# A change to a kernel

A Trainium2 kernel in raw Bass. Each change is traced through the code before it is run; then its result is given, and at the end why.

## The inputs

From the reference program:

~~~python
D_MODEL = 1024
BATCH = 1
SEQ = 512
DEPTH = 2
HEAD_DIM = 64
N_HEADS = D_MODEL // HEAD_DIM
SB_HEADS = N_HEADS // 2
NSA_HEADS = N_HEADS - SB_HEADS
NSA_KV_GROUPS = 2
FOX_HEADS = N_HEADS
CMP_LEN = 32
CMP_STRIDE = 16
SEL_LEN = 64
SEL_TOP = 16
WINDOW = 512
N_BRANCH = 3
Q_BLOCK = 128
ROPE_THETA = 500000.0
ROT_DIM = HEAD_DIM // 4
D_FF = 256 * ((8 * D_MODEL // 3 + 255) // 256)
CONV_WIDTH = 3
NORM_EPS = 1e-6
N_EVEN = (DEPTH + 1) // 2
N_ODD = DEPTH // 2
SB_W = SB_HEADS * HEAD_DIM
NSA_QW = NSA_HEADS * HEAD_DIM
NSA_KVW = NSA_KV_GROUPS * HEAD_DIM
EVEN_SPLITS = (SB_W, SB_W, SB_W, NSA_QW) + (NSA_KVW,) * 6 + (NSA_HEADS * N_BRANCH,)
EVEN_IN = sum(EVEN_SPLITS)
FOX_W = FOX_HEADS * HEAD_DIM
ODD_SPLITS = (FOX_W, FOX_W, FOX_W, FOX_HEADS)
ODD_IN = sum(ODD_SPLITS)
DEPTH_2 = 1
CTX_LEN = 256
GRID_W = 64
NA_HEADS = 8
NA_WIDTH = NA_HEADS * HEAD_DIM
NA_WIN_ROWS = 8
NA_WIN_COLS = 16
GM_GROUPS = 8
GM_CHUNK = 128
GM_WIDTH = D_MODEL // 2
PEER_HEADS = 8
EPS = 1e-6
def setup_inputs(seed=0):
    out = dict(first_inputs(seed))
    for name, value in second_inputs(seed + 1).items():
        if name != "x":
            out[name + "_2"] = value
    return out
def setup_inputs(seed=0):
    import zlib
    import numpy as np
    out = dict(_drawn_inputs(seed))
    spreads = {}
    factors = {'attn_norm': 2.957,
     'ev_cmp_pos_k': 8.0,
     'ffn_conv_b': 3.838,
     'final_norm': 2.691,
     'ctx_2': 6.579,
     'c_ctx_2': 4.355,
     'ada_b_2': 3.747,
     'norm1_g_2': 8.0,
     'norm2_g_2': 192.842,
     'na_rpb_2': 200.0,
     'gm_ln_g_2': 64.0,
     'gm_bs_2': 34.594,
     'w_proj_a_2': 2.861,
     'final_g_2': 178.181}
    for name, (base, spread) in spreads.items():
        noise = np.random.default_rng([zlib.crc32(name.encode()), seed]).standard_normal(out[name].shape)
        drawn = base * np.exp(spread * noise) if base else spread * noise
        out[name] = jnp.asarray(drawn.astype(out[name].dtype))
    for name, factor in factors.items():
        out[name] = (out[name] * factor).astype(out[name].dtype)
    return out
~~~

## The kernel

This version passes the check below. Parts that the changes do not touch are left out, as marked.

~~~python
import itertools
from contextlib import ExitStack
import numpy as np
import concourse.bass as bass
from concourse import mybir
F32 = mybir.dt.float32
F32R = mybir.dt.float32r
U32 = mybir.dt.uint32
ALU = mybir.AluOpType
ACT = mybir.ActivationFunctionType
AX = mybir.AxisListType
P = 128
D = 1024
KT = D // P
# ... lines 15 to 28 left out
HK = 128
# ... lines 30 to 36 left out
G_TOK = 32
TD = T - P
G_BATCH = TD // G_TOK
PEER_GROUPS = 16
AHEAD = 6
FILLS = {n: a for a, n in enumerate((0, 2, 3, 5, 6, 8))}
SCALE = 0.125
# ... lines 44 to 67 left out
    def next(self, *event):
        self.n += self.step
        if event:
            self.marks[event] = self.n
        return self.sem, self.step
    def mark(self, *event):
        self.marks[event] = self.n
    def here(self):
        return self.sem, self.n
    def at(self, *event):
        return self.sem, self.known[event] if self.known else 1
class Bank:
    def __init__(self, table, signals):
        self.known, self.signals, self.marks = table.get("taken", {}), signals, {}
    def taken(self, u, signal):
        self.marks[u] = (signal.name, signal.n)
    def at(self, u):
        name, n = self.known.get(u, ("act_done", 1))
        return self.signals[name].sem, n
def program(nc, io, table):
    top = ExitStack()
    te, ve, sc, gp, sy = nc.tensor, nc.vector, nc.scalar, nc.gpsimd, nc.sync
# ... lines 90 to 95 left out
    w_hi_made, w_lo_made, w_used = signal("weights_hi"), signal("weights_lo"), signal("weights_used")
    bank_of = Bank(table, signals)
    def sb(stack, name, shape, dt=F32):
        return stack.enter_context(nc.sbuf_tensor(name, shape, dt))
    bank = [top.enter_context(nc.psum_tensor(f"bank{b}", [P, 512], F32)) for b in range(8)]
    lin = bank[0:2]
# ... lines 102 to 140 left out
    def fetch_weights(U):
        for u in U:
            src, s = units[u], raw_slot[u]
            if raw_before[u] is not None:
                sy.wait_ge(*w_lo_made.at(raw_before[u]))
            sy.dma_start(w_raw[s][:, 0:width(u)], io[src][fetched[src]]).then_inc(*w_in[s].next(u))
            fetched[src] += 1
    def take(n, fetch=True):
        a = taken_units[0]
        taken_units[0] += n
        U = list(range(a, a + n))
        if fetch:
            fetch_weights(U)
        return U
    def width(u):
        return FFH * P if units[u] == "w11" else D
    def split_hi(u):
        if u < n_units:
            s, n = u % 2, width(u)
            sc.wait_ge(*w_in[raw_slot[u]].at(u))
            if u >= 2:
                sc.wait_ge(*w_used.at(u - 2))
            sc.activation(w_hi[s][:, 0:n], w_raw[raw_slot[u]][:, 0:n], ACT.Copy).then_inc(*w_hi_made.next(u))
    def split_lo(u):
        if u < n_units:
            s, n = u % 2, width(u)
            ve.wait_ge(*w_hi_made.at(u))
            ve.tensor_tensor(w_lo[s][:, 0:n], w_raw[raw_slot[u]][:, 0:n], w_hi[s][:, 0:n], ALU.subtract).then_inc(*w_lo_made.next(u))
# ... lines 169 to 173 left out
    def unit(u, groups, ready=None):
        s = u % 2
        te.wait_ge(*w_hi_made.at(u))
        if u >= 2:
            te.wait_ge(*bank_of.at(u - 2))
        step = 0
        for low in (False, True):
            if low:
                te.wait_ge(*w_lo_made.at(u))
            for out, blocks in groups:
                for k, (w, hi, lo) in enumerate(blocks):
# ... lines 185 to 187 left out
                    for wt, moving in (((wl, hi),) if low else ((wh, hi), (wh, lo))):
                        m = te.matmul(out, wt, moving, start=(not low and k == 0 and moving is hi), stop=(low and k == len(blocks) - 1))
                        step += 1
                        if low and out is groups[-1][0] and k == len(blocks) - 1:
                            m.then_inc(*w_used.next(u))
                        if step % 3 == 0:
                            yield
    def run(steps, n=1 << 30):
        for _ in range(n):
            if next(steps, "ended") == "ended":
                break
# ... lines 199 to 209 left out
    def loaded(name):
        return signal(name, 16)
# ... lines 212 to 261 left out
    def rstd_scalar(name):
# ... lines 263 to 265 left out
        sc.activation(ny[:, :], t_bank[1][:, :], ACT.Copy).then_inc(*act.next(name, "rstd"))
# ... lines 267 to 350 left out
    def twin_norm(name, ctx_name, before, squares, cx, hc_hi, hc_lo):
# ... lines 352 to 379 left out
        def scalar():
# ... lines 381 to 385 left out
            sc.activation(ny[:, :], s_bank[1][:, :], ACT.Copy).then_inc(*act.next("final", "rstd"))
# ... lines 387 to 425 left out
    def out_scalar(name, U, then=None, gain=None):
# ... lines 427 to 433 left out
    def out_vector(name, U, then=None, gain=None, by=None, beside=None):
        for n, u in enumerate(U):
# ... lines 436 to 438 left out
            ve.wait_ge(*w_used.at(u))
            if by is None:
                ve.tensor_tensor(x[:, n, :], lin[u % 2][:, :], x[:, n, :], ALU.add).then_inc(*dve.next(name, "x", n))
            else:
                ve.scalar_tensor_tensor(x[:, n, :], lin[u % 2][:, :], by(n), x[:, n, :], ALU.mult, ALU.add).then_inc(*dve.next(name, "x", n))
# ... lines 444 to 446 left out
    def out_proj(name, before, hi, lo, then, gain=None, by=None):
        U = take(KT)
# ... lines 449 to 487 left out
    def nsa(norm_name, st, o_hi, o_lo):
        names = ("gates", "k_cmp", "v_cmp", "k_sel", "k_win", "v_sel", "v_win")
        U, UQ = dict(zip(names, take(7))), take(4)
# ... lines 491 to 590 left out
        def first_vector():
            def take_made(name):
                u = U[name]
                ve.wait_ge(*w_used.at(u))
                n = 24 if name == "gates" else P
                scaled(made[name][:, :], lin[u % 2][0:n, :], n).then_inc(*dve.next("made", name))
# ... lines 597 to 639 left out
            ve.wait_ge(*w_used.at(UQ[0]))
# ... lines 641 to 644 left out
        slots = 4 * TT * 3
# ... lines 646 to 700 left out
        def scalar():
            after(sc, "nsa projections")
            for g in range(slots + 3):
                m, b, p, i, w = place(g)
                if 2 <= g < slots + 2:
                    m2, b2, p2, i2, w2 = place(g - 2)
                    for hh in range(2):
# ... lines 708 to 711 left out
                        sc.activation(PT[hh][b2][0:n, 0:(w2 + P - 1) // P, :], t_bank[hh][0:n, 0:max(w2, P)].rearrange("p (j q) -> p j q", q=P),
                                      ACT.Copy).then_inc(*act.next("nsa moved", hh, g - 2))
# ... lines 714 to 721 left out
                if g >= 3 and (g - 3) % 12 == 11:
                    p2 = (g - 3) // 12
                    sc.wait_ge(*pe.at("nsa sums", 1, g - 3))
                    sc.activation(o_hi[:, 4 + p2, :], o_banks[p2 % 2][:, :], ACT.Copy).then_inc(*act.next("nsa out", p2))
        def vector():
            ve.wait_ge(*pool.at("masks"))
            for g in range(slots + 3):
# ... lines 729 to 751 left out
                if g < slots:
                    if p < 3 and g % 12 == 2:
                        split_lo(UQ[p + 1] + 1)
                    if p < 3 and g % 12 == 9:
                        ve.wait_ge(*w_used.at(UQ[p + 1]))
# ... lines 757 to 781 left out
    def pair_scalar(U, buffers, s, name, p):
# ... lines 783 to 789 left out
        turned(v[s][:, :, :], lin[U[2] % 2], TT).then_inc(*act.next(name, "ready", p))
        bank_of.taken(U[2], act)
    def pair_tensor(U, buffers, name, p):
# ... lines 793 to 796 left out
        turn(vT, lin[U[2] % 2], TT).then_inc(*pe.next(name, "v turned", p))
        yield
    def pair_vector(U, buffers, s, name, p, gain=None, flip=False):
        q, k, v, vT = buffers
        for n, dst in enumerate((q[s], k[s], vT)):
# ... lines 802 to 804 left out
            ve.wait_ge(*w_used.at(U[n]))
            to = dst[:, ::-1] if flip and n else dst[:, :]
            if n == 0 and gain is not None:
                ve.scalar_tensor_tensor(dst[:, :], lin[U[n] % 2][:, :], gain, ny[:, :], ALU.mult, ALU.mult).then_inc(*dve.next(name, "q", p))
            else:
                scaled(to, lin[U[n] % 2][:, :]).then_inc(*dve.next(name, "qkv"[n], p))
# ... lines 811 to 813 left out
    def stick(before, st, o_hi, o_lo):
        U = [take(3) for _ in range(4)]
# ... lines 816 to 828 left out
        def tensor():
            after(te, before)
            run(pair_tensor(U[0], buffers, "sb", 0))
            for m in range(steps + 2):
# ... lines 833 to 835 left out
                if i == 0:
                    more = pair_tensor(U[p + 1], buffers, "sb", p + 1) if p < 3 else iter(())
# ... lines 838 to 867 left out
        def scalar():
# ... lines 869 to 872 left out
            for m in range(steps + 2):
# ... lines 874 to 876 left out
                if i == 0:
                    more = pair_scalar(U[p + 1], buffers, (p + 1) % 2, "sb", p + 1) if p < 3 else iter(())
# ... lines 879 to 889 left out
                if m >= 2:
                    for hh in range(2):
                        sc.wait_ge(*pe.at("sb turned", hh, m - 2))
                        sc.activation(PT[hh][m % 2][:, 0:i2 + 1, :], t_bank[hh][:, 0:(i2 + 1) * P].rearrange("p (j q) -> p j q", q=P),
                                      ACT.Copy).then_inc(*act.next("sb moved", hh, m - 2))
# ... lines 895 to 906 left out
                if m >= 2 and i2 == TT - 1:
                    sc.wait_ge(*pe.at("sb sums", 1, m - 2))
                    sc.activation(o_hi[:, p2, :], o_banks[p2 % 2][:, :], ACT.Copy).then_inc(*act.next("sb out", p2))
        def vector():
# ... lines 911 to 915 left out
            for m in range(steps + 2):
# ... lines 917 to 919 left out
                if i == 0:
                    more = pair_vector(U[p + 1], buffers, (p + 1) % 2, "sb", p + 1, flip=True) if p < 3 else iter(())
# ... lines 922 to 952 left out
    def modulation(layer, before, st):
        RING = 4
# ... lines 955 to 995 left out
    def ffn(layer, norm_name, before, st, then, gain=None):
# ... lines 997 to 1015 left out
        def scalar():
            for half, (U, V) in enumerate(halves):
                for f in range(FFH):
# ... lines 1019 to 1033 left out
                    sc.activation(g_hi[:, f, :], gf[:, :], ACT.Copy).then_inc(*act.next(name, "g hi", half, f))
# ... lines 1035 to 1047 left out
        def vector():
            products = products_vector()
            for half, (U, V) in enumerate(halves):
                for f in range(FFH):
# ... lines 1052 to 1062 left out
                    ve.wait_ge(*w_used.at(ua))
                    ve.wait_ge(*dve.here())
                    scaled(a_in[:, 2:T + 2], lin[ua % 2][:, :]).then_inc(*dve.next(name, "a", half, f))
# ... lines 1066 to 1076 left out
                    ve.wait_ge(*w_used.at(ub))
                    scaled(bn[:, :], lin[ub % 2][:, :]).then_inc(*dve.next(name, "b", half, f))
# ... lines 1079 to 1109 left out
    def fox(norm_name, before, st, o_hi, o_lo):
        uf = take(1)[0]
        U = [take(3) for _ in range(8)]
# ... lines 1113 to 1131 left out
        def tensor():
# ... lines 1133 to 1136 left out
            turn(vT, lin[U[0][2] % 2], TT).then_inc(*pe.next("fx", "v turned", 0))
            for m in range(steps + 1):
                p, i = divmod(m, TT)
                kw = (i + 1) * P
                if i == 0:
                    more = pair_tensor(U[p + 1], buffers, "fx", p + 1) if p < 7 else iter(())
# ... lines 1143 to 1174 left out
        def scalar():
# ... lines 1176 to 1190 left out
            turned(v[0][:, :, :], lin[U[0][2] % 2], TT).then_inc(*act.next("fx", "ready", 0))
            bank_of.taken(U[0][2], act)
            for m in range(steps + 1):
                p, i = divmod(m, TT)
                kw = (i + 1) * P
                if i == 0:
                    more = pair_scalar(U[p + 1], buffers, (p + 1) % 2, "fx", p + 1) if p < 7 else iter(())
                if m:
                    p2, i2 = divmod(m - 1, TT)
                    for hh in range(2):
                        sc.wait_ge(*pe.at("fx turned", hh, m - 1))
                        sc.activation(PT[hh][(m - 1) % 2][:, 0:i2 + 1, :], t_bank[hh][:, 0:(i2 + 1) * P].rearrange("p (j q) -> p j q", q=P),
                                      ACT.Copy).then_inc(*act.next("fx moved", hh, m - 1))
# ... lines 1204 to 1211 left out
                if m and i == 0:
                    sc.wait_ge(*pe.at("fx sums", 1, m - 1))
                    sc.activation(o_hi[:, p2, :], o_banks[p2 % 2][:, :], ACT.Copy).then_inc(*act.next("fx out", p2))
        def vector():
# ... lines 1216 to 1220 left out
            ve.wait_ge(*w_used.at(uf))
            scaled(z[:, :], lin[uf % 2][:, :]).then_inc(*dve.next("fx f"))
            bank_of.taken(uf, dve)
            ve.wait_ge(*w_used.at(U[0][0]))
            ve.scalar_tensor_tensor(q[0][:, :], lin[U[0][0] % 2][:, :], -SCALE, ny[:, :], ALU.mult, ALU.mult).then_inc(*dve.next("fx", "q", 0))
# ... lines 1226 to 1237 left out
            ve.wait_ge(*w_used.at(U[0][1]))
            scaled(k[0][:, :], lin[U[0][1] % 2][:, :]).then_inc(*dve.next("fx", "k", 0))
            bank_of.taken(U[0][1], dve)
            split_lo(U[0][2] + 1)
            ve.wait_ge(*w_used.at(U[0][2]))
            scaled(vT[:, :], lin[U[0][2] % 2][:, :]).then_inc(*dve.next("fx", "v", 0))
# ... lines 1244 to 1246 left out
            for m in range(steps + 1):
                p, i = divmod(m, TT)
                kw = (i + 1) * P
                if i == 0:
                    more = pair_vector(U[p + 1], buffers, (p + 1) % 2, "fx", p + 1, -SCALE) if p < 7 else iter(())
# ... lines 1252 to 1286 left out
    def neighbour(norm_name, before, st, y_hi, y_lo, hc_hi, hc_lo):
        U = [take(3) for _ in range(4)]
# ... lines 1289 to 1308 left out
        def pair_tensor_ctx(p):
# ... lines 1310 to 1322 left out
            turn(vT, lin[U[p][2] % 2], TT).then_inc(*pe.next("na v turned", p))
# ... lines 1324 to 1326 left out
        def pair_scalar_ctx(p):
# ... lines 1328 to 1331 left out
            for n, dst in enumerate((q[s][:, :], k[s][:, local], vT[:, local])):
# ... lines 1333 to 1337 left out
                sc.wait_ge(*w_used.at(u))
                sc.activation(dst.rearrange("p (c r) -> p c r", c=DH), by_column(lin[u % 2][:, :]), ACT.Copy,
                              scale=1.0 if n else -SCALE).then_inc(*act.next("na", "qkv"[n], p))
                if n:
                    sc.activation((k[s] if n == 1 else vT)[:, NA_CTX:], x_bank[:, (n - 1) * CTX:n * CTX], ACT.Copy).then_inc(*act.next("na ctx", n, p))
# ... lines 1343 to 1346 left out
            turned(v[s][:, 0:TT, :], lin[U[p][2] % 2], TT).then_inc(*act.next())
# ... lines 1348 to 1356 left out
        def tensor():
            run(pair_tensor_ctx(0))
            for m in range(steps + 1):
                p, i = divmod(m, TT)
                if i == 0:
                    more = pair_tensor_ctx(p + 1) if p < 3 else iter(())
# ... lines 1363 to 1391 left out
        def scalar():
# ... lines 1393 to 1396 left out
            for m in range(steps + 1):
                p, i = divmod(m, TT)
                if i == 0:
                    more = pair_scalar_ctx(p + 1) if p < 3 else iter(())
# ... lines 1401 to 1415 left out
                if m and i == 0:
                    p2 = p - 1
                    sc.wait_ge(*pe.at("na sums", 1, m - 1))
                    sc.activation(y_hi[:, p2, :].rearrange("p (r c) -> p r c", c=DH), by_row(o_bank[:, :]), ACT.Copy).then_inc(*act.next("na out", p2))
        def vector():
            after(ve, before)
            run(pair_vector_ctx(0))
            for m in range(steps + 1):
                p, i = divmod(m, TT)
                if i == 0:
                    more = pair_vector_ctx(p + 1) if p < 3 else iter(())
# ... lines 1427 to 1469 left out
    def gating(before, st, y_hi, y_lo):
        V, U = take(CT), take(CT)
# ... lines 1472 to 1512 left out
        def scalar():
# ... lines 1514 to 1517 left out
            for k, u in enumerate(V):
                split_hi(u + 1)
                sc.wait_ge(*w_used.at(u))
                sc.activation(gv[:, k, :], lin[u % 2][:, :], ACT.Gelu_apprx_tanh).then_inc(*act.next("gv", k))
                bank_of.taken(u, act)
            def gelu_u(k):
                u = U[k]
                split_hi(u + 1)
                sc.wait_ge(*w_used.at(u))
                sc.activation(gu[:, k, :], lin[u % 2][:, :], ACT.Gelu_apprx_tanh).then_inc(*act.next("gu", k))
# ... lines 1528 to 1536 left out
            sc.wait_ge(*w_used.at(U[2]))
            sc.activation(gu[:, 2, :], lin[U[2] % 2][:, :], ACT.Gelu_apprx_tanh).then_inc(*act.next("gu", 2))
# ... lines 1539 to 1542 left out
            for n in range(TT):
                sc.wait_ge(*pe.at("gv turned", n))
                sc.activation(vn[:, n, :], t_bank[n % 2][:, :], ACT.Copy).then_inc(*act.next("vn", n))
            for k in range(CT):
                sc.wait_ge(*dve.at("gm mixed", k))
                sc.activation(y_hi[:, k, :], mix[k % 2][:, :], ACT.Copy).then_inc(*act.next("gm hi", k))
        def vector():
# ... lines 1550 to 1558 left out
            split_lo(U[1] + 1)
            split_lo(U[2] + 1)
# ... lines 1561 to 1566 left out
            split_lo(U[3] + 1)
# ... lines 1568 to 1582 left out
    def merge(before, st, a_hi, a_lo, b_hi, b_lo, m_hi, m_lo):
        U = [take(3) for _ in range(KT)]
# ... lines 1585 to 1587 left out
        def tensor():
            after(te, before)
            for n, (ua, ub, uc) in enumerate(U):
# ... lines 1591 to 1594 left out
                run(unit(uc, [(lin[uc % 2][:, :], [(k, a_hi[:, k, :], a_lo[:, k, :]) for k in range(CT)]),
                              (x_bank[:, :], [(CT + k, b_hi[:, k, :], b_lo[:, k, :]) for k in range(CT)])]))
        def scalar():
            after(sc, before)
            sc.preload_act_table_set("sigmoid_and_others")
            for n, (ua, ub, uc) in enumerate(U):
                for name, u, dst in (("ga", ua, ga), ("gb", ub, gb)):
                    split_hi(u + 1)
                    sc.wait_ge(*w_used.at(u))
                    if n:
                        sc.wait_ge(*dve.at("merged", n - 1))
                    sc.activation(dst[:, :], lin[u % 2][:, :], ACT.Sigmoid).then_inc(*act.next(name, n))
                    bank_of.taken(u, act)
                split_hi(uc + 1)
                sc.wait_ge(*dve.at("merged", n))
                sc.activation(m_hi[:, n, :], mm[:, :], ACT.Copy).then_inc(*act.next("m hi", n))
        def vector():
            after(ve, before)
            for n, (ua, ub, uc) in enumerate(U):
                for u in (ua, ub, uc):
                    split_lo(u + 1)
                ve.wait_ge(*w_used.at(uc))
                ve.wait_ge(*act.at("gb", n))
                ve.tensor_tensor(ga[:, :], lin[uc % 2][:, :], ga[:, :], ALU.mult).then_inc(*dve.next("merge a", n))
                bank_of.taken(uc, dve)
# ... lines 1620 to 1628 left out
    u_dram = nc.dram_tensor("hidden_ahead", (AHEAD * H8, P, TD), F32).ap()
    g_dram = nc.dram_tensor("expert_weights", (G_BATCH, P, HK, G_TOK), F32).ap()
    u_out = [signal(f"u_out{b}", 16) for b in range(2)]
    g_out = [signal(f"g_out{b}", 16) for b in range(2)]
    dense = slice(P, T)
    hd_blocks = [(k, h_hi[:, k, dense], h_lo[:, k, dense]) for k in range(KT)]
    def hd_unit(u):
        return unit(u, [(lin[u % 2][:, 0:TD], hd_blocks)])
    def ahead_scalar(U, stage, first):
        for n, u in enumerate(U, first):
            b = n % 2
            split_hi(u + 1)
            yield
            sc.wait_ge(*w_used.at(u))
            if n >= 2:
                sc.wait_ge(*u_out[b].at(n - 2))
            sc.activation(stage[b][:, :], lin[u % 2][:, 0:TD], ACT.Copy).then_inc(*act.next("ahead", n))
            bank_of.taken(u, act)
            sc.wait_ge(*act.here())
            sc.dma_start(u_dram[n], stage[b][:, :]).then_inc(*u_out[b].next(n))
# ... lines 1649 to 1662 left out
    def keys(before, st, vals, index, work):
        U = take(16)
# ... lines 1665 to 1667 left out
        keys_in = loaded("keys_in")
# ... lines 1669 to 1681 left out
        def scalar():
            after(sc, before)
            sc.dma_start(keysT[:, :, :], io["keys"]).then_inc(*keys_in.next("in"))
            for j in range(17):
                if j < 16:
                    u = U[j]
                    split_hi(u + 1)
                    sc.wait_ge(*w_used.at(u))
                    if j >= 2:
                        sc.wait_ge(*pe.at("key scores", j - 2))
                    sc.activation(qT[j % 2][:, :], lin[u % 2][:, :], ACT.Copy).then_inc(*act.next("query", j))
                    bank_of.taken(u, act)
                if j:
# ... lines 1695 to 1698 left out
                    sc.activation(ps[b][:, :, :], t_bank[b][:, :].rearrange("p (n k) -> p n k", n=TT), ACT.Copy).then_inc(*act.next("key scores", j - 1))
# ... lines 1700 to 1719 left out
    def combine(before, st, vals, index, work, stage, gT, iT, jT, less_g, less_i, own_h, own_g, own_e, first_rows):
        U = take(32)
# ... lines 1722 to 1736 left out
        slot16_in = loaded("slot16_in")
        def turn_res(i):
            te.wait_ge(*dve.at("slots", i))
            if i >= 2:
                te.wait_ge(*act.at("slots", i - 1))
            for n in range(3):
                m = te.transpose(t_bank[0][:, n * P:(n + 1) * P], res[i % 2][:, n, :], ident[:, :])
            m.then_inc(*pe.next("slots", i))
        def tensor():
            after(te, before)
            for n, u in enumerate(U):
                run(hd_unit(u))
# ... lines 1749 to 1757 left out
        def take_res(i):
            sc.wait_ge(*pe.at("slots", i))
            for n, dst, scale in ((0, gT, 1.0), (1, iT, 1.0), (2, jT, 1.0), (0, less_g, -1.0), (1, less_i, -1.0)):
                sc.activation(dst[:, (i - 1) * P:i * P], t_bank[0][:, n * P:(n + 1) * P], ACT.Copy, scale=scale).then_inc(*act.next("slots", i))
        def scalar():
# ... lines 1763 to 1765 left out
            more = ahead_scalar(U, stage, 0)
# ... lines 1767 to 1769 left out
            run(more, 14)
            sc.wait_ge(*pe.at("whole h"))
            for half in range(2):
                sc.activation(own_h[:, half * KT // 2:(half + 1) * KT // 2, :], o_banks[half][:, :].rearrange("p (k c) -> p k c", c=P), ACT.Copy).then_inc(*act.next("own h"))
            exp(0)
            run(more, 16)
            exp(1)
            run(more, 16)
            exp(2)
            run(more)
# ... lines 1780 to 1783 left out
        def vector():
# ... lines 1785 to 1787 left out
            def finish(i):
# ... lines 1789 to 1797 left out
                ve.tensor_reduce(r[:, 2, :], o3[1], AX.X, ALU.add).then_inc(*dve.next("slots", i))
                ve.wait_ge(*dve.here())
                if i == 0:
                    ve.scalar_tensor_tensor(own_f[:, :], r[:, 1, :], float(P), r[:, 2, :], ALU.mult, ALU.add).then_inc(*dve.next())
                    ve.wait_ge(*dve.here())
                    ve.tensor_copy(own_e[:, :], own_f[:, :]).then_inc(*dve.next("own e"))
                    ve.tensor_copy(own_g[:, :], r[:, 0, :]).then_inc(*dve.next("own g"))
                    ve.wait_ge(*dve.here())
            o3 = [o[:, :, :, :].rearrange("p h k a -> p (h k) a") for o in oh]
            for i in range(TT):
# ... lines 1808 to 1825 left out
                for n, (at, by) in enumerate(((32, -8.0), (48, -4.0), (64, -3.0))):
# ... lines 1827 to 1841 left out
                if i == 3:
                    ve.wait_ge(*pe.at("slots", 1))
# ... lines 1844 to 1862 left out
                        o = oh[1][:, heads, :, :]
                        gp.wait_ge(*dve.at("places", 1, i))
                        gp.tensor_tensor(o, o, idxf[:, heads, 1, :].unsqueeze(2).to_broadcast([P, 4, K16, K16]), ALU.mult).then_inc(*pool.next("picked", i))
        tensor()
        scalar()
        vector()
# ... lines 1869 to 1875 stand in the diff
        B = [sb(st, f"oneB{b}", [P, 4, P]) for b in range(HOLD)]
        G = [sb(st, f"G{b}", [P, HK, G_TOK]) for b in range(2)]
        away = [sb(st, f"away{b}", [P, P]) for b in range(2)]
        iota_in = loaded("iota_in")
        banks = s_bank + t_bank
        groups = TD // 4
# ... lines 1882 to 1889 stand in the diff
                if s >= 4:
                    te.wait_ge(*act.at("G", s - 4))
# ... lines 1892 to 1898 stand in the diff
            more = ahead_scalar(U, stage, 32)
            sc.wait_ge(*iota_in.at("in"))
            def last_one(s):
                if s < groups:
                    t = 4 * s + 3
                    if s >= HOLD:
# ... lines 1905 to 1907 left out
                    sc.activation(away[s % 2][:, :], iota[:, :], ACT.Abs, bias=less_i[:, t:t + 1]).then_inc(*act.next())
                    sc.wait_ge(*act.here())
                    sc.activation(A[s % HOLD][:, 3, :], away[s % 2][:, :], ACT.Relu, scale=less_g[:, t:t + 1],
                                  bias=gT[:, t:t + 1]).then_inc(*act.next("last one A", s))
            for s in range(3):
                last_one(s)
# ... lines 1914 to 1920 stand in the diff
                last_one(s + 3)
                sc.wait_ge(*pe.at("G", s))
                sc.activation(G[half][:, :, grp * 4:grp * 4 + 4], banks[s % 4][:, :].rearrange("p (t i) -> p i t", t=4),
                              ACT.Copy).then_inc(*act.next("G", s))
                if grp == G_TOK // 4 - 1:
                    sc.wait_ge(*act.here())
                    sc.dma_start(g_dram[batch], G[half][:, :, :]).then_inc(*g_out[half].next(batch))
            run(more)
        def vector():
            after(ve, before)
            ve.wait_ge(*iota_in.at("in"))
            for s in range(groups):
                if s >= HOLD:
                    ve.wait_ge(*pe.at("G", s - HOLD))
                for n in range(3):
                    t = 4 * s + n
                    ve.tensor_scalar(A[s % HOLD][:, n, :], iota[:, :], iT[:, t:t + 1], gT[:, t:t + 1], ALU.is_equal, ALU.mult).then_inc(*dve.next("one A", s))
                if s % 2 == 0:
                    ve.tensor_tensor(B[s % HOLD][:, :, :], iota[:, :].unsqueeze(1).to_broadcast([P, 4, P]),
# ... lines 1940 to 1947 stand in the diff
            gp.wait_ge(*iota_in.at("in"))
            for s in range(1, groups, 2):
                if s >= HOLD:
                    gp.wait_ge(*pe.at("G", s - HOLD))
                for n in range(4):
                    t = 4 * s + n
                    gp.tensor_scalar(B[s % HOLD][:, n, :], iota[:, :], jT[:, t:t + 1], None, ALU.is_equal).then_inc(*pool.next("one B", s))
        tensor()
        scalar()
# ... lines 1957 to 1962 stand in the diff
        n = 0
        for c in range(SLOTS // CHUNK + 1):
            for kind, chunk in (("u", c), ("v", c - 1)):
                if 0 <= chunk < SLOTS // CHUNK:
                    for slot in range(chunk * CHUNK, (chunk + 1) * CHUNK):
                        yield n, kind, slot
                        n += 1
    def fetch_row(ring, own_e, n, kind, slot):
        if n >= RING:
            gp.wait_ge(*dve.at("own row", n - RING))
        gp.indirect_dma_start(ring[n % RING][:, :], None, io["u_rows" if kind == "u" else "v_rows"],
                              bass.IndirectOffsetOnAxis(ap=own_e[:, slot:slot + 1], axis=0)).then_inc(*rows_in[n % RING].next(n))
    def first_rows(ring, own_e):
# ... lines 1976 to 1982 stand in the diff
            if n in FILLS:
                ahead.append(take(KT, False))
        Gin = sb(st, "Gin", [P, G_BATCH, H8, G_TOK])
# ... lines 1986 to 1991 stand in the diff
        g_in = [loaded(f"G_in{half}") for half in range(2)]
        quarter_in = [loaded(f"ahead_in{s}") for s in range(2)]
        fetches = 2 * SLOTS
        room, start = [], 5
        for n in range(len(whole)):
# ... lines 1997 to 2001 left out
        def fetch_g(g, half, last):
            if last is not None:
                sy.wait_ge(*dve.at("weighted", last, KT // 2 * half + KT // 2 - 1))
            i = slice(KT // 2 * half, KT // 2 * (half + 1))
            sy.dma_start(Gin[:, :, i, :].rearrange("p b i t -> p b (i t)"),
                         g_dram[:, :, g * H8 + i.start:g * H8 + i.stop, :].rearrange("b p i t -> p b (i t)")).then_inc(*g_in[half].next(g))
        def fetch_ahead(a, q):
            if a < AHEAD:
                if q >= 2:
                    sy.wait_ge(*act.at("gelu", a, 2 * q - 3))
                elif a:
                    sy.wait_ge(*act.at("gelu", a - 1, 2 * q + 5))
                at = a * KT + 2 * q
                sy.dma_start(quarters[q % 2][:, :, :], u_dram[at:at + 2, :, :].rearrange("u p t -> p u t")).then_inc(*quarter_in[q % 2].next(a, q))
        def out_units(V, g, hi, lo):
            blocks = [(k, hi[:, k, :], lo[:, k, :]) for k in range(KT)]
            for n, u in enumerate(V):
                run(unit(u, [(lin[u % 2][:, 0:TD], blocks)], (lambda k: dve.at("e", g, k)) if n == 0 else None))
                if g == PEER_GROUPS - 1 and n == 0:
                    te.wait_ge(*dve.at("own row", fetches - 1))
                    for k in range(KT):
                        m = te.transpose(s_bank[k // 4][:, k % 4 * P:(k % 4 + 1) * P], own_y[:, k, :], ident[:, :])
# ... lines 2024 to 2029 stand in the diff
                out_units(V, g, *e_parts[0])
                if n in FILLS:
                    out_units(ahead[FILLS[n]], FILLS[n], *e_parts[1])
        order = []
        def gelu(g, j, src):
# ... lines 2035 to 2038 left out
        def hidden_hi(g, j, hi):
            sc.wait_ge(*dve.at("weighted", g, j))
            sc.activation(hi[:, j, :], af[j % 2], ACT.Copy).then_inc(*act.next("e hi", g, j))
        def hidden_lo(g, j, hi, lo, own, n):
# ... lines 2043 to 2047 left out
            run(own, n)
            ve.wait_ge(*act.at("e hi", g, j))
            ve.tensor_tensor(lo[:, j, :], f, hi[:, j, :], ALU.subtract).then_inc(*dve.next("e", g, j))
        def fill_scalar(a, j):
            if j == 0 and a:
                sc.wait_ge(*w_used.at(ahead[a - 1][KT - 1]))
            if j % 2 == 0:
                sc.wait_ge(*quarter_in[j // 2 % 2].at(a, j // 2))
            gelu(a, j, quarters[j // 2 % 2][:, j % 2, :])
            hidden_hi(a, j, e_parts[1][0])
        def own_scalar():
            for n, kind, slot in own_rows():
                if kind == "u" and slot % CHUNK == CHUNK - 1:
                    now = slice(slot + 1 - CHUNK, slot + 1)
                    sc.wait_ge(*dve.at("own row", n))
                    sc.activation(own_w[:, now], own_a[:, now], ACT.Gelu_apprx_tanh).then_inc(*act.next("own gelu", slot))
                yield
        def own_vector():
            for n, kind, slot in own_rows():
                row = ring[n % RING][:, :].rearrange("p (k c) -> p k c", c=P)
                if kind == "v" and slot % CHUNK == 0:
                    now = slice(slot, slot + CHUNK)
                    ve.wait_ge(*act.at("own gelu", slot + CHUNK - 1))
                    ve.tensor_tensor(own_w[:, now], own_w[:, now], own_g[:, now], ALU.mult).then_inc(*dve.next())
                    ve.wait_ge(*dve.here())
                ve.wait_ge(*rows_in[n % RING].at(n))
                if kind == "u":
                    ve.scalar_tensor_tensor(row, row, 1.0, own_h[:, :, :], ALU.mult, ALU.mult,
                                            accum_out=own_a[:, slot:slot + 1]).then_inc(*dve.next("own row", n))
                elif slot == 0:
                    ve.tensor_scalar(own_y, row, own_w[:, 0:1], None, ALU.mult).then_inc(*dve.next("own row", n))
                else:
                    ve.wait_ge(*dve.at("own sum", slot - 1))
                    ve.scalar_tensor_tensor(own_y, row, own_w[:, slot:slot + 1], own_y, ALU.mult, ALU.add).then_inc(*dve.next("own row", n))
                if kind == "v":
                    dve.mark("own sum", slot)
                yield
# ... lines 2085 to 2090 stand in the diff
            def own_rows_done():
                run(own, used_by(done - 1) - used_by(done - 2))
            for i, (g, U, V) in enumerate(whole):
                for j, u in enumerate(U):
                    split_hi(u + 1)
                    sc.wait_ge(*w_used.at(u))
                    gelu(g, j, lin[u % 2][:, 0:TD])
                    bank_of.taken(u, act)
# ... lines 2099 to 2101 left out
                for n, u in enumerate(V):
                    split_hi(u + 1)
# ... lines 2104 to 2112 left out
                if i in FILLS:
                    for u in ahead[FILLS[i]]:
                        split_hi(u + 1)
                        own_rows_done()
                        done += 1
        def add_out(n, u, g):
            ve.wait_ge(*w_used.at(u))
            ve.scalar_tensor_tensor(x[:, n, dense], lin[u % 2][:, 0:TD], mod[:, 5 * KT + n, 0:1], x[:, n, dense], ALU.mult, ALU.add).then_inc(*dve.next("peer", "x", g, n))
            bank_of.taken(u, dve)
        def add_own():
            ve.wait_ge(*pe.at("own y"))
            for n in range(KT):
                ve.scalar_tensor_tensor(x[:, n, 0:P], s_bank[n // 4][:, n % 4 * P:(n % 4 + 1) * P], mod[:, 5 * KT + n, 0:1], x[:, n, 0:P],
# ... lines 2126 to 2131 stand in the diff
                for j, u in enumerate(U):
                    split_lo(u + 1)
                    if i == 0 and j == 0:
                        run(own, start)
                    hidden_lo(g, j, *e_parts[0], own, used_by(done) - used_by(done - 1))
                    done += 1
                for n, u in enumerate(V):
                    split_lo(u + 1)
                    if i in FILLS:
                        hidden_lo(FILLS[i], n, *e_parts[1], own, used_by(done) - used_by(done - 1))
                    else:
                        run(own, used_by(done) - used_by(done - 1))
# ... lines 2144 to 2148 left out
                if i in FILLS:
                    for n, u in enumerate(ahead[FILLS[i]]):
                        split_lo(u + 1)
                        run(own, used_by(done) - used_by(done - 1))
                        done += 1
                        add_out(n, u, FILLS[i])
        def sync():
# ... lines 2156 to 2166 stand in the diff
                if i:
                    fetch_weights(U)
                fetch_weights(V[:2])
                if i in FILLS:
                    a = FILLS[i]
                    fetch_g(a, 0, g)
# ... lines 2173 to 2177 left out
                    fetch_weights(ahead[a][:1])
                    fetch_g(g + 1, 0, a)
                    fetch_weights(ahead[a][1:2])
                    fetch_ahead(a + 1, 0)
                    fetch_weights(ahead[a][2:4])
                    fetch_ahead(a + 1, 1)
                    fetch_g(g + 1, 1, a)
                    fetch_weights(ahead[a][4:])
# ... lines 2186 to 2192 left out
        def gpsimd():
            rows = itertools.islice(own_rows(), RING, None)
            for n, kind, slot in rows:
                fetch_row(ring, own_e, n, kind, slot)
            after(gp, before)
            gp.wait_ge(*pe.at("own y"))
# ... lines 2199 to 2219 left out
    with ExitStack() as st:
        o_hi = sb(st, "o_hi", [P, KT, T], F32R)
        o_lo = sb(st, "o_lo", [P, KT, T], F32R)
        with ExitStack() as s2:
            nsa("attn0", s2, o_hi, o_lo)
        with ExitStack() as s2:
            stick("nsa", s2, o_hi, o_lo)
# ... lines 2227 to 2229 left out
    with ExitStack() as st:
        o_hi = sb(st, "fo_hi", [P, KT, T], F32R)
        o_lo = sb(st, "fo_lo", [P, KT, T], F32R)
        with ExitStack() as s2:
            fox("attn1", "ffn0", s2, o_hi, o_lo)
        out_proj("od_out", "fox", o_hi, o_lo, "ffn_norm1", ffn_gain[1])
    with ExitStack() as st:
        cx = sb(st, "ctx_x", [P, KT, CTX])
        cx_in = loaded("ctx_in")
# ... lines 2239 to 2242 left out
        with ExitStack() as s2:
            ffn(1, "ffn_norm1", "od_out", s2, "final")
        ya = [sb(st, f"ya{p}", [P, CT, T], F32R) for p in range(2)]
        with ExitStack() as s2:
            hc_hi = sb(s2, "hc_hi", [P, KT, CTX], F32R)
            hc_lo = sb(s2, "hc_lo", [P, KT, CTX], F32R)
            twin_norm("norm1", "ctx", "ffn1", "final", cx, hc_hi, hc_lo)
            neighbour("norm1", "ctx", s2, *ya, hc_hi, hc_lo)
        yb = [sb(st, f"yb{p}", [P, CT, T], F32R) for p in range(2)]
        with ExitStack() as s2:
            gating("neighbour", s2, *yb)
        with ExitStack() as s2:
            m_hi = sb(s2, "m_hi", [P, KT, T], F32R)
            m_lo = sb(s2, "m_lo", [P, KT, T], F32R)
            merge("gating", s2, *ya, *yb, m_hi, m_lo)
            out_proj("out2", "merge", m_hi, m_lo, "norm2", by=lambda n: mod[:, 2 * KT + n, 0:1])
    norm("norm2", "out2", "norm2", lambda k: scaled_g[:, 2, k:k + 1], lambda k: mod[:, 3 * KT + k, 0:1])
    with ExitStack() as st:
        ring = [sb(st, f"own_row{r}", [P, D]) for r in range(RING)]
        own = sb(st, "own_h", [P, KT, P]), sb(st, "own_g", [P, HK]), sb(st, "own_e", [P, HK], U32)
        s1 = ExitStack()
        stage = [sb(s1, f"u_stage{b}", [P, TD]) for b in range(2)]
        slots = [sb(s1, n, [P, TD]) for n in ("gT", "iT", "jT", "less_g", "less_i")]
        with ExitStack() as s2:
            tops = sb(s2, "pvals", [P, TT, 16, K16]), sb(s2, "pindex", [P, TT, 16, K16], U32)
            work = [sb(s2, f"pwork{j}", [P, 256]) for j in range(2)]
            with ExitStack() as s3:
# ... lines 2270 to 2278 stand in the diff
    found = {name: s.marks for name, s in signals.items()}
    found["taken"] = bank_of.marks
    top.close()
    return found
def units_of(w, blocks=KT):
# ... lines 2284 to 2331 left out
def layout(a):
# ... lines 2333 to 2365 left out
    U = a["peer_u_2"][0].reshape(PEER_GROUPS, 8, P, KT, P).transpose(0, 1, 4, 3, 2).reshape(PEER_GROUPS, 8, P, D)
    V = a["peer_v_2"][0].reshape(PEER_GROUPS, 8, P, KT, P).transpose(0, 3, 2, 1, 4).reshape(PEER_GROUPS, 8, P, D)
    u8.append(U[:AHEAD].reshape(-1, P, D))
    for n, g in enumerate(range(AHEAD, PEER_GROUPS)):
# ... lines 2370 to 2391 left out
    for n, key in enumerate(("ev_cmp_w_k", "ev_cmp_w_v")):
# ... lines 2393 to 2422 left out
~~~

## The check

Each version is built for the chip and then run in the instruction-level simulator with its race detector on. The run must end, and the outputs must be finite and agree with the reference within bounds. A version can fail by a data race, a semaphore race, a deadlock, NaN or inf, wrong values, a read of memory that it has not written, or a refusal by the build. The simulator fills memory that was never written with NaN and refuses most reads of bytes that still belong to an earlier tile.

## Change 1, to the kernel above

~~~diff
--- before.py
+++ after.py
@@ -1869,7 +1869,7 @@
         gpsimd()
         ended("combine")
     def scatter(before, st, stage, gT, iT, jT, less_g, less_i):
-        U = take(16)
+        U, late = take(14), take(2)
         iota = sb(st, "iota", [P, P])
         HOLD = 5
         A = [sb(st, f"oneA{b}", [P, 4, P]) for b in range(HOLD)]
@@ -1882,8 +1882,8 @@
         def tensor():
             after(te, before)
             for s in range(groups):
-                if s % 6 == 0:
-                    more = hd_unit(U[s // 6])
+                if s % 7 == 0:
+                    more = hd_unit(U[s // 7])
                 te.wait_ge(*dve.at("one A", s))
                 te.wait_ge(*act.at("last one A", s))
                 te.wait_ge(*(pool if s % 2 else dve).at("one B", s))
@@ -1892,7 +1892,8 @@
                 for n in range(4):
                     m = te.matmul(banks[s % 4][:, n * P:(n + 1) * P], B[s % HOLD][:, n, :], A[s % HOLD][:, n, :], start=True, stop=True)
                 m.then_inc(*pe.next("G", s))
-                run(more, (2, 1, 1, 2, 1, 2)[s % 6])
+                run(more, 2 if s % 7 == 0 else 1)
+            run(more)
         def scalar():
             after(sc, before)
             sc.dma_start(iota[:, :], tabs("iota", P)).then_inc(*iota_in.next("in"))
@@ -1914,7 +1915,7 @@
             for s in range(groups):
                 batch, grp = divmod(s, G_TOK // 4)
                 half = batch % 2
-                if s % 6 == 2 or s >= 6 and s % 6 == 1:
+                if s % 7 == 2 or s >= 7 and s % 7 == 1:
                     run(more, 1)
                 if grp == 0 and batch >= 2:
                     sc.wait_ge(*g_out[half].at(batch - 2))
@@ -1940,8 +1941,8 @@
                                      jT[:, 4 * s:4 * s + 4].unsqueeze(2).to_broadcast([P, 4, P]), ALU.is_equal).then_inc(*dve.next("one B", s))
                 if s == 7:
                     ve.wait_ge(*w_lo_made.at(U[0]))
-                if s % 6 == 1 and s >= 6:
-                    split_lo(U[s // 6 - 1] + 1)
+                if s % 7 == 1 and s >= 7:
+                    split_lo(U[s // 7 - 1] + 1)
             split_lo(U[-1] + 1)
         def gpsimd():
             after(gp, before)
@@ -1957,6 +1958,7 @@
         vector()
         gpsimd()
         ended("scatter")
+        return late
     SLOTS, CHUNK, RING = HK, 8, 8
     rows_in = [signal(f"rows_in{r}", 16) for r in range(RING)]
     def own_rows():
@@ -1976,7 +1978,7 @@
         gp.wait_ge(*dve.at("own e"))
         for n, kind, slot in itertools.islice(own_rows(), RING):
             fetch_row(ring, own_e, n, kind, slot)
-    def experts(before, st, ring, own_h, own_g, own_e):
+    def experts(before, st, ring, own_h, own_g, own_e, late):
         whole, ahead = [], []
         for n, g in enumerate(range(AHEAD, PEER_GROUPS)):
             whole.append((g, take(KT, False), take(KT, False)))
@@ -1986,6 +1988,7 @@
         af = [hf[j][:, 0:TD] for j in range(2)]
         e_parts = [[sb(st, f"e_{n}{b}", [P, KT, TD], F32R) for n in ("hi", "lo")] for b in range(2)]
         quarters = [sb(st, f"ahead{s}", [P, 2, TD]) for s in range(2)]
+        late_out = [loaded(f"late_out{b}") for b in range(2)]
         own_a = sb(st, "own_a", [P, SLOTS])
         own_w = sb(st, "own_w", [P, SLOTS])
         own_y = sums[:, :].rearrange("p (k c) -> p k c", c=P)
@@ -2024,6 +2027,8 @@
                     m.then_inc(*pe.next("own y"))
         def tensor():
             after(te, before)
+            for u in late:
+                run(hd_unit(u))
             for n, (g, U, V) in enumerate(whole):
                 for u in U:
                     run(hd_unit(u))
@@ -2085,6 +2090,14 @@
         def scalar():
             after(sc, before)
             sc.preload_act_table_set("gelu_apprx_tanh_and_others")
+            for b, u in enumerate(late):
+                split_hi(u + 1)
+                sc.wait_ge(*w_used.at(u))
+                sc.wait_ge(*g_out[1 - b].at(G_BATCH - 1 - b))
+                sc.activation(quarters[b][:, 0, :], lin[u % 2][:, 0:TD], ACT.Copy).then_inc(*act.next("ahead", KT * AHEAD - 2 + b))
+                bank_of.taken(u, act)
+                sc.wait_ge(*act.here())
+                sc.dma_start(u_dram[KT * AHEAD - 2 + b], quarters[b][:, 0, :]).then_inc(*late_out[b].next("out"))
             own = own_scalar()
             run(own, start)
             done = 0
@@ -2126,6 +2139,8 @@
                                         ALU.mult, ALU.add).then_inc(*dve.next())
         def vector():
             after(ve, before)
+            for u in late:
+                split_lo(u + 1)
             own = own_vector()
             done = 0
             for i, (g, U, V) in enumerate(whole):
@@ -2156,11 +2171,13 @@
             fetch_weights(whole[0][1][:5])
             after(sy, before)
             for b in range(2):
-                sy.wait_ge(*u_out[b].at(KT * AHEAD - 2 + b))
+                sy.wait_ge(*u_out[b].at(KT * AHEAD - 4 + b))
                 sy.wait_ge(*g_out[b].at(G_BATCH - 2 + b))
             fetch_g(AHEAD, 0, None)
             fetch_g(AHEAD, 1, None)
             fetch_weights(whole[0][1][5:])
+            for b in range(2):
+                sy.wait_ge(*late_out[b].at("out"))
             fetch_ahead(0, 0)
             fetch_ahead(0, 1)
             for i, (g, U, V) in enumerate(whole):
@@ -2270,9 +2287,9 @@
                 keys("norm2", s3, *tops, work)
             combine("keys", s2, *tops, work, stage, *slots, *own, lambda: first_rows(ring, own[2]))
         with ExitStack() as s2:
-            scatter("combine", s2, stage, *slots)
+            late = scatter("combine", s2, stage, *slots)
         s1.close()
-        experts("scatter", st, ring, *own)
+        experts("scatter", st, ring, *own, late)
     y_out = signal("y_out", 16)
     norm_out("final_g", "peer", "peer", lambda k: col("final_g", k), y_out)
     assert taken_units[0] == n_units
~~~

### Trace

1. Hunks in order.
   - `scatter` takes its 16 units as `U` (14) and `late` (2).
   - Its tensor loop paces one `hd_unit` per 7 groups, with 2 then 1 steps, and drains with `run(more)`.
   - Its scalar pacing moves to `s % 7`.
   - Its vector `split_lo` pacing moves to `s % 7 == 1`. `late` is returned.
   - `experts` gains `late` and the semaphores `late_out0/1`.
   - Its tensor runs two extra `hd_unit`s on `lin`.
   - Its scalar evacuates them through `quarters[b][:, 0, :]` into `u_dram[46]` and `u_dram[47]`.
   - Its vector adds two `split_lo` calls.
   - Sync waits `u_out` 44/45 in place of 46/47, then `late_out`.
   - The call sites pass `late`.

2. Take order. `U, late = take(14), take(2)` evaluates left to right, and both fetch. The sync queue therefore loads the same 16 units in the same order. The global unit numbering is unchanged, and `assert taken_units[0] == n_units` is unaffected.

3. Tensor pacing. TD = 384, so `groups` = 96, and `s // 7` runs from 0 to 13, which is 14 units. One unit issues 8 blocks × 2 products, then 8 low ones: 24 matmuls, with a yield every third, so 8 yields. Are the 8 steps per seven groups (2+6) too few, when the old pattern gave 9? At step 24 `m.then_inc(*w_used.next(u))` stands before `yield`, so the eighth step has issued everything; the old ninth only ended the generator. The last unit starts at s = 91 and gets 2+1+1+1+1 = 6 steps. The new `run(more)` issues the other two.

4. Scalar pacing. The generator yields after `split_hi(u + 1)`. What follows its `dma_start` is left out, so whether there is a second yield there is not printed. The two calls per period suggest two.
   - With two, s = 2 splits U[1], s = 8 evacuates U[0], and s = 9 splits U[2].
   - At the end s = 92 evacuates U[12], s = 93 splits U[13]+1 = late[0], and the final `run(more)` evacuates U[13].
   - U[0]'s `w_used` is issued in the tensor's s = 6, before the scalar's s = 8. In general scalar s = 7k+8 needs tensor s = 7k+6. That needs `act "G"` 7k+2 and `last one A` 7k+6, both earlier on the scalar queue.

   No cycle arises here.

5. Vector pacing. s = 8 makes lo of U[1], and s = 92 makes lo of U[13]. The trailing `split_lo(U[-1] + 1)` makes late[0]. For unit k the low pass begins in its sixth step, at tensor s = 7k+4. The vector supplies lo at s = 7k+1, whose hold is only `pe "G"` 7k−4. `ve.wait_ge(*w_lo_made.at(U[0]))` at s = 7 still precedes the first split. The bank for unit k+1 needs U[k−1] evacuated, which happens at scalar s = 7k+1, ahead of tensor s = 7k+7. This is live.

6. Handover of late units.
   - Tensor late[0]: hi was made in scatter's scalar s = 93, lo at scatter's vector end, and `bank_of.at(u - 2)` is U[12].
   - Scalar b = 0 splits late[1] after `w_used` of U[13]. Vector then makes its lo, and tensor runs it.
   - Scalar b = 1 splits `whole[0]`'s U0, and the vector's second trip makes its lo.

   The main loops begin with `split_hi(u + 1)` and `split_lo(u + 1)` at U0+1, so no unit is skipped or doubled. U0's matmuls into `lin` wait for late[0]'s `bank_of.taken(u, act)`.

7. Could sync stall in `fetch_weights(whole[0][1][:5])`, now that lo of late[1] and U0 comes later? The ring length is left out. Those splits need only late weights, already queued ahead of these five, and U0's own fetch. `after(ve, before)` and `after(sc, before)` look back to scatter, not to this sync code. The later `late_out` wait depends on the scalar prologue alone, which needs nothing sync issues after U0's fetch. No circular wait shows.

8. Does `quarters` overlay memory still in use? Bytes counted from the start of `s1`:
   - `stage` 2×1536 and `slots` 5×1536 end at 10752.
   - In scatter, `iota` ends at 11264, A (5×2048) at 21504, B at 31744, G[0] at 48128, G[1] at 64512, and `away` at 65536.
   - In experts, `Gin` is 12×8×32×4 = 12288 with H8 = 8 (128 keys over 16 groups). `e_parts` adds 4×12288, to 61440. `quarters[0]` is 61440–64512 and `quarters[1]` is 64512–67584.

   So `quarters[0]` lies on the tail of G[1], whose last reader is the DMA of batch 11. The line `g_out[1 - b].at(G_BATCH - 1 - b)` for b = 0 is `g_out[1].at(11)`, which is the right one. For b = 1 it is `g_out[0].at(10)`. `quarters[1]` covers `away`, used only by the scalar engine, behind `after(sc, before)`. Neither touches `stage`, so omitting a `u_out` wait on the scalar is harmless.

9. Sync's `u_out` waits. Combine numbers 0–31 and scatter 32–45, so the last stores from `stage` are 44 (b = 0) and 45 (b = 1). `KT * AHEAD - 4 + b` names exactly these, and those marks exist. `Gin` covers `stage`, and `fetch_g` follows these waits and `g_out` 10/11.

10. DRAM and `quarters` reuse. The late stores go to `u_dram[46]` and `[47]`, read by `fetch_ahead(5, 3)` at 5·8+6 = 46. Sync waits for both `late_out` before `fetch_ahead(0, 0)`. The full count of 16 means the data has landed, as the Trainium skill's DMA page says. The same wait keeps `fetch_ahead(0, …)` from overwriting `quarters` while the late stores read them. `sc.wait_ge(*act.here())` orders the copy before its store.

11. Legality. The new ACTIVATE Copy reads PSUM fp32 and writes SBUF fp32, and the store is issued from the scalar queue. Copy is in every table set by the skill's ScalarE page, so the gelu preload does no harm. Each `late_out` semaphore has one DMA, so no two transfers share it. No new SBUF tensor is added. Two semaphores are added; the total is not printed.

12. Weighing. The pacing counts, bank handover, unit numbering and DRAM indices all close. The riskiest new access is the scalar's early write of `quarters[0]` over G[1], closed by `sc.wait_ge(*g_out[1 - b].at(G_BATCH - 1 - b))`. Remaining doubt lies in left-out lines: the generator's second yield, the raw ring, and what `after` waits for. The forecast is that the version passes.

Verdict before the run: it passes the check (chance of passing: 85 in 100).

### Result

The version passed the check. It also gave the right result on a Trainium2 chip.

## Why change 1 passed

A near version failed with a semaphore race:

~~~text
SemaphoreRace: SP (I-22981) waits for semaphore $118 u_out1 >= 368, which can be met by Activation (I-22253) (incremented it to 368) and also by Activation (I-29333) (incremented it to 384): on hardware the wait may pass after either.
~~~

From that version to this one:

~~~diff
--- before.py
+++ after.py
@@ -1989,4 +1989,5 @@
         e_parts = [[sb(st, f"e_{n}{b}", [P, KT, TD], F32R) for n in ("hi", "lo")] for b in range(2)]
         quarters = [sb(st, f"ahead{s}", [P, 2, TD]) for s in range(2)]
+        late_out = [loaded(f"late_out{b}") for b in range(2)]
         own_a = sb(st, "own_a", [P, SLOTS])
         own_w = sb(st, "own_w", [P, SLOTS])
@@ -2097,5 +2098,5 @@
                 bank_of.taken(u, act)
                 sc.wait_ge(*act.here())
-                sc.dma_start(u_dram[KT * AHEAD - 2 + b], quarters[b][:, 0, :]).then_inc(*u_out[b].next(KT * AHEAD - 2 + b))
+                sc.dma_start(u_dram[KT * AHEAD - 2 + b], quarters[b][:, 0, :]).then_inc(*late_out[b].next("out"))
             own = own_scalar()
             run(own, start)
@@ -2177,5 +2178,5 @@
             fetch_weights(whole[0][1][5:])
             for b in range(2):
-                sy.wait_ge(*u_out[b].at(KT * AHEAD - 2 + b))
+                sy.wait_ge(*late_out[b].at("out"))
             fetch_ahead(0, 0)
             fetch_ahead(0, 1)
~~~

It could most easily have broken at sync's `sy.wait_ge(*u_out[b].at(KT * AHEAD - 4 + b))`, now placed before the late stores are known to be out. Each `u_out[b]` takes every second store at 16 apiece, so n = 45 is the 23rd on `u_out1`: 23 × 16 = 368. n = 47 would make 384. In the near version the late store used `u_out[b].next(KT * AHEAD - 2 + b)`, and no printed line on the scalar queue holds it until SP has passed the 368 wait or until store 45 has raised `u_out1` to 368. The message names exactly this: the wait "can be met by" the increment to 368 "and also by" the one to 384.

Here `.then_inc(*late_out[b].next("out"))` leaves stores 44 and 45 as the last on `u_out0` and `u_out1`, and gives each `late_out[b]` a single increment, awaited before `fetch_ahead(0, 0)`. The rule comes from the message. The Trainium skill's DMA page gives the chip's side: two DMAs in flight on one semaphore can fill each other's count. SP could then let `fetch_g(AHEAD, 0, None)` overwrite `stage` while store 45 still reads it (near version on a chip: not run).

The kernel before the change waited for 46 and 47, the final increments, so nothing later could meet those waits.

The trace in hindsight. Step 11 decided it: "Each `late_out` semaphore has one DMA, so no two transfers share it"; step 9 named 44 and 45 as the last stores from `stage`. Neither asked what sharing `u_out` would have done, and step 12 ranked the `quarters[0]` write higher.

Step 5 is false in "whose hold is only `pe "G"` 7k−4": `split_lo` also waits `w_hi_made.at(u)`, which the scalar supplies for U[k] at s = 7k−5, so liveness stands.

Step 4 guessed the second yield of `ahead_scalar`; step 7 lacked the raw ring's length, and steps 7 and 8 relied on the unprinted `after`. The result settles for the checker that nothing deadlocks or races there, and that the semaphore total fits.

To carry over. When a change moves a DMA later but keeps an earlier wait on the semaphore it used, check whether its increment is ordered after that wait or after the increments that the wait counts; a separate semaphore for the moved DMA, as here, removes the ambiguity.
